# A change to a kernel

A Trainium2 kernel in raw Bass. Each change is traced through the code before it is run; then its result is given, and at the end why.

## The inputs

From the reference program:

~~~python
D_MODEL = 1024
BATCH = 1
SEQ = 512
DEPTH = 2
HEAD_DIM = 64
ROPE_THETA = 10000.0
Q_BLOCK = 128
A_HEADS = 8
A_KV_HEADS = 2
A_WINDOW = 128
B_HEADS = 4
IDX_HEADS = 4
IDX_DIM = 64
IDX_TOPK_MAX = 256
IDX_W_SCALE = (IDX_HEADS * IDX_DIM) ** -0.5
C_HEADS = 4
C_NOPE = 64
C_ROPE = 32
C_V = 64
C_Q_RANK = 256
C_KV_RANK = 128
A_Q = A_HEADS * HEAD_DIM
A_KV = A_KV_HEADS * HEAD_DIM
B_Q = B_HEADS * HEAD_DIM
B_KV = HEAD_DIM
IDX_Q = IDX_HEADS * IDX_DIM
IN_SPLITS = (A_Q, A_KV, A_KV, B_Q, B_KV, B_KV, IDX_Q, IDX_DIM, IDX_HEADS, C_Q_RANK, C_KV_RANK, C_ROPE)
IN_COLS = A_Q + 2 * A_KV + B_Q + 2 * B_KV + IDX_Q + IDX_DIM + IDX_HEADS + C_Q_RANK + C_KV_RANK + C_ROPE
MIX_WIDTH = A_HEADS * HEAD_DIM + B_HEADS * HEAD_DIM + C_HEADS * C_V
N_EXPERTS = 16
N_GROUPS = 4
EXPERTS_PER_GROUP = N_EXPERTS // N_GROUPS
TOP_K = 2
D_EXPERT = 256
DEEPNORM_ALPHA = (2 * DEPTH) ** 0.25
DEEPNORM_BETA = (8 * DEPTH) ** -0.25
LN_EPS = 1e-5
RMS_EPS = 1e-6
N_A_LAYERS = DEPTH // 2
def setup_inputs(seed=0):
    out = dict(first_inputs(seed))
    for name, value in second_inputs(seed + 1).items():
        if name != "x":
            out[name + "_2"] = value
    return out
def setup_inputs(seed=0):
    import zlib
    import numpy as np
    out = dict(_drawn_inputs(seed))
    spreads = {}
    factors = {'attn_sinks': 6.903, 'c_q_norm_g': 8.0, 'c_kv_norm_g': 8.0}
    for name, (base, spread) in spreads.items():
        noise = np.random.default_rng([zlib.crc32(name.encode()), seed]).standard_normal(out[name].shape)
        drawn = base * np.exp(spread * noise) if base else spread * noise
        out[name] = __import__('jax').numpy.asarray(drawn.astype(out[name].dtype))
    for name, factor in factors.items():
        out[name] = (out[name] * factor).astype(out[name].dtype)
    return out
~~~

## The kernel

This version passes the check below. Parts that the changes do not touch are left out, as marked.

~~~python
from contextlib import ExitStack
import numpy as np
import concourse.bass as bass
from concourse import mybir
F32, F32R, I32 = mybir.dt.float32, mybir.dt.float32r, mybir.dt.int32
ALU = mybir.AluOpType
ACT = mybir.ActivationFunctionType
AX = mybir.AxisListType
P, T, D, L = 128, 512, 1024, 2
KD = D // P
NT = T // P
HD = 64
# ... lines 13 to 15 left out
E, TOKG = 16, 4
# ... lines 17 to 41 left out
def build_program(nc, a, out):
    keys_dram = [nc.dram_tensor(f"keys_scratch_{n}", (P, KD * T), F32R, kind="Internal").ap() for n in ("hi", "lo")]
    with ExitStack() as ctx:
        cursor = [(nc.sbuf_base + 63) // 64 * 64]
        def sb(name, shape, dt=F32):
            size = int(np.prod(shape[1:])) * 4
            t = nc.alloc_sbuf_tensor_at(name, shape, dt, offset=cursor[0])
            cursor[0] += (size + 31) // 32 * 32
            assert cursor[0] <= nc.sbuf_usable_end, name
            return t
# ... lines 52 to 57 left out
        xs_hi = sb("xs_hi", [P, KD, T], F32R)
        at_xs_lo = cursor[0]
        xs_lo = sb("xs_lo", [P, KD, T], F32R)
# ... lines 61 to 69 left out
        rstd = sb("rstd", [P, T])
# ... lines 71 to 78 left out
        col = sb("attn_cols", [P, 4, 8])
        region0 = cursor[0]
        tabs, tabc = sb("rope_tab", [P, 2, T]), sb("rope_tab_c", [P, T])
# ... lines 82 to 88 stand in the diff
        region1 = cursor[0]
        heads = sb("heads", [P, N_ROPE, T])
        cfeat = sb("c_feat", [P, 3, T])
# ... lines 92 to 119 left out
        rt, pairs = sb("router_work", [P, 8, 64]), sb("router_pairs", [P, 2, 256])
# ... lines 121 to 157 left out
        gt2 = over(at_sums, "gates_by_slot", [E, SLOTS])
        gates_t = over(at_rstd, "logits", [E, T])
# ... lines 160 to 178 left out
        g_hi, g_lo = (over(at_rot, f"gates_{n}", [P, NT * E], F32R, at) for n, at in (("hi", 2048), ("lo", 2304)))
# ... lines 180 to 182 left out
        FOUR_LO = [w2_lo[:, 0, :], w2_lo[:, 1, :], w_lo[:, 0, 0:W_FULL], w_lo[:, 1, 0:W_FULL]]
        FOUR_BANKS = (0, 1, 5, 6, 7, 4)
        AHEAD = [[F_SIZE[FIRST[q][0]] for q in range(4)], [W_FULL] * 4]
# ... lines 186 to 191 stand in the diff
        w_landed = [sem(f"w_landed{s}") for s in range(RING)]
        w_hi_done = sem("w_hi_done")
        w_split = sem("w_split")
        acc_full = sem("acc_full")
        acc_free = [sem(f"acc_free{b}") for b in range(RING)]
        consts_made = sem("consts_made")
# ... lines 198 to 204 stand in the diff
        act_copied, heads_ready, qc_ready = sem("act_copied"), sem("heads_ready"), sem("qc_ready")
        kr_ready, kr_copied = sem("kr_ready"), sem("kr_copied")
        c_tile, c_hi_done, c_ready = sem("c_tile"), sem("c_hi_done"), sem("c_ready")
# ... lines 208 to 210 left out
        s_full, masked, p_exp, p_norm = sem("s_full"), sem("masked"), sem("p_exp"), sem("p_norm")
        pt_full, pt_copied = sem("pt_full"), sem("pt_copied")
# ... lines 213 to 220 stand in the diff
        group_ready, rank_full, sel_ready = sem("group_ready"), sem("rank_full"), sem("sel_ready")
        xt_full, xt_hi_done, xt_split = sem("x_rows_full"), sem("x_rows_hi_done"), sem("x_rows_split")
        xg_full, xg_by_act, xg_by_dve = sem("x_slots_full"), sem("x_slots_by_act"), sem("x_slots_by_dve")
        g_hi_done, g_split = sem("gates_hi_done"), sem("gates_split")
# ... lines 225 to 291 left out
        def norm_tile(m):
            return (tmp, rot)[m // 2 % 2][:, m % 2, :]
# ... lines 294 to 307 left out
        def hold(eng, sem_, value):
            eng.wait_ge(sem_, value)
            eng.sem_inc(waited, 1)
        block = ctx.enter_context(nc.Block())
        @block.sync
        def _(sp):
# ... lines 314 to 316 left out
            for s in range(2):
                half = slice(s * KD // 2, (s + 1) * KD // 2)
                sp.dma_start(x[:, half, :].rearrange("p k t -> p (k t)"),
                             a["xT"][:, half.start * T:half.stop * T]).then_inc(x_landed[s], 16)
                load(0, s, W_FULL, a["w_in"][4 + FIRST[s][1]])
            for dst, src in ((flat(tabs), a["tab"]), *((t[32 * q:32 * q + 32, :], a["tabc"][r:r + 32, :]) for t, r in ((tabc, 0), (sinc, 32)) for q in range(4)),
                             (mask_a[:, :], a["mask_a"]), (mask_c[:, :], a["mask_c"]), (tri[:, :], a["tri"]),
                             (ident[:, :], a["ident"]), (wr[:, :], a["w_router"]),
# ... lines 325 to 430 left out
        def _(pool):
# ... lines 432 to 436 left out
            def add_up(n0, values=None):
# ... lines 438 to 443 left out
                if values is not None:
                    nc.gpsimd.tensor_tensor(sum1[:, :], sum1[:, :], values[:, KD - 2, :], ALU.add).then_inc(sum_done, 1)
            for l in range(L):
# ... lines 447 to 472 left out
                for st in range(STEPS):
                    pool.wait_ge(dn_hi, 2 * (l * STEPS + st) + 2)
                    nc.gpsimd.tensor_tensor(m_lo[5][:, :], dn_stage[1][:, :], m_hi[5][:, :].bitcast(F32), ALU.subtract).then_inc(dn_lo_pool, 1)
# ... lines 476 to 499 left out
        def _(pe):
            def three(o, lh, ll, rh, rl_, start, stop):
                pe.matmul(o, lh, rh, start=start, stop=False)
                pe.matmul(o, lh, rl_, start=False, stop=False)
                return pe.matmul(o, ll, rh, start=False, stop=stop)
# ... lines 505 to 507 left out
            def first_tile(fill, outs):
                pe.wait_ge(xs_hi_done, 8 * fill + 1)
# ... lines 510 to 512 left out
                pe.wait_ge(xs_ready, 8 * fill + 1)
                for o, hi, _ in outs:
                    pe.matmul(o, hi, xs_lo[:, 0, :], start=False, stop=False)
            def first_pair(jp, ap, fill, banks, meanwhile=None):
                for s in range(2):
                    begin(jp, s, ap, s)
                for k in range(KD):
# ... lines 520 to 524 left out
                    pe.wait_ge(xs_ready, 8 * fill + k + 1)
# ... lines 526 to 530 left out
            def first_four(jp, ap, fill, M3=P, meanwhile=None):
# ... lines 532 to 534 left out
                for k in range(KD):
# ... lines 536 to 541 left out
                    pe.wait_ge(xs_ready, 8 * fill + k + 1)
# ... lines 543 to 548 left out
            def job(jp, s, ap, b, hi, lo, K=KD, M=P, waits=None, before=None, order=None, bank=None):
# ... lines 550 to 571 left out
            def layer_sums(n, n0):
# ... lines 573 to 576 left out
                if n % 2 == 0:
                    pe.wait_ge(sum_done, n + 1)
# ... lines 579 to 585 left out
                if n % 2:
                    pe.wait_ge(sum_done, n + 1)
# ... lines 588 to 590 left out
            def spread_mean(n, b):
                pe.wait_ge(mean_ready, n + 1)
# ... lines 593 to 595 left out
                last.then_inc(mean_out, 1)
# ... lines 597 to 619 left out
            def centred(m, b):
                pe.matmul(ps[:, b, :], ident[:, :], x[:, m, :], start=True, stop=False)
                for q in range(NT):
                    last = pe.matmul(ps[:, b, q * P:q * P + P], small[:, 8 + q:9 + q].to_broadcast([P, P]), ident[:, :],
                                     start=False, stop=q == NT - 1)
                last.then_inc(mean_out, 1)
# ... lines 626 to 721 left out
            def moe(l, c):
# ... lines 723 to 736 left out
                last.then_inc(xt_full, 1)
                for k in range(KD):
# ... lines 739 to 744 left out
                    for i, t in [(i, t) for t in range(NT) for i in range(4)] if k == 0 else [(i, t) for i in range(4) for t in range(NT)]:
                        if k == 0 and i == 0:
                            pe.wait_ge(sel_ready, l * NT + t + 1)
                        s0, n, half = parts_x[i]
# ... lines 749 to 752 left out
                pe.wait_ge(g_split, l + 1)
# ... lines 754 to 782 left out
                def down(st):
# ... lines 784 to 787 left out
                    for i in range(2):
                        pe.wait_ge((dn_lo, dn_lo_pool)[i], st0 + st + 1)
                        for f in range(2):
                            at = slice(f * P, f * P + P)
                            last = three(ps[:, 4 + 2 * (tile % 2) + i, :], ht_hi[:, st % 2, at], ht_lo[:, st % 2, at],
# ... lines 793 to 807 left out
                def back(m, tiles):
                    for i in tiles:
                        if i == NTILES - 1:
                            pe.wait_ge(ys_split, (l + 1) * NTILES)
                        for half in (xg_hi, xg_lo):
                            last = pe.matmul(ps[:, m % 2, :], half[:, i, m * P:m * P + P], selt[:, i, :],
                                             start=i == 0 and half is xg_hi, stop=i == NTILES - 1 and half is xg_lo)
# ... lines 815 to 829 left out
            for l in range(L):
# ... lines 831 to 843 left out
                if l == 0:
                    for s in range(2):
                        job(j, s, c, s, xs_hi, xs_lo, waits=(xs_ready, 0))
                else:
                    first_four(j, c, 2 * l, M3=68)
                for i in range(2 if l == 0 else 4, 17):
                    late = {2: 2, 3: 2}.get(i // 2, 0) if l > 0 else 0
                    job(j + i // 2, i % 2, c + i // 2 - late, i % 2, xs_hi, xs_lo, M={"kr": 64, "vb": 68}.get(FIRST[i][0], P),
# ... lines 852 to 867 left out
                for i in range(4):
                    for k in range(2):
# ... lines 870 to 872 left out
                        last = three(ps[:, UP_BANKS[i], :], w_hi[:, 1, m:m + P], w_lo[:, 1, m:m + P],
# ... lines 874 to 876 left out
                for i in range(2):
# ... lines 878 to 880 left out
                    three(ps[:, UP_BANKS[4 + i], :], w_hi[:, 1, m:m + P], w_lo[:, 1, m:m + P],
                          cs_hi[:, 2, :], cs_lo[:, 2, :], True, True).then_inc(acc_full, 1)
                for i in range(2):
# ... lines 884 to 887 left out
                    for t in (2 * i, 2 * i + 1):
                        last = three(ps[:, UP_BANKS[6 + i], 256 * (t % 2):256 * (t % 2) + 256],
# ... lines 890 to 903 left out
                with_stats(l * 16, lambda m: job(j + 9 + m // 2, m % 2, c + 12 + (m + 1) // 2, 1 - m % 2, xs_hi, xs_lo,
# ... lines 905 to 907 left out
                spread_mean(2 * l, CENTRE)
                centred(0, 4)
# ... lines 910 to 942 stand in the diff
                spread(3 * l + 2, [RB])
                keep_clock(3)
            def first_jobs(name, j, c, hi=xs_hi, lo=xs_lo):
                if name in PAIRED:
                    first_pair(j, c, FILL[name], PAIRED[name], lambda: norm_sums(SQ[name]))
                    spread(NORM[name], [RB])
                    for s in range(2):
                        job(j + 1, s, c, s, hi, lo)
# ... lines 951 to 953 left out
                for s in range(2):
                    job(j + 2, s, c, s, hi, lo, bank=FOUR_BANKS[4 + s])
                for s in range(2):
                    job(j + 3, s, c + 1, s, hi, lo)
            def dense(name):
                j, c, n = JS[name], AS[name], int(name[3])
                first_jobs(name, j, c)
                for g in range(2):
                    with pe.Fori(4 - 4 * g, GK) as i:
                        for s in range(2):
                            job(j + 15 * g + i, s, c + 15 * g + i, s, xs_hi, xs_lo)
                    h_tiles = (h_ready, n * 22 + g * GK)
# ... lines 966 to 977 left out
            def pooling():
                j, c = JS["pool"], AS["pool"]
                first_jobs("pool", j, c)
                with pe.Fori(2, 4) as i:
                    for s in range(2):
                        job(j + i, s, c + i, s, xs_hi, xs_lo)
# ... lines 984 to 987 left out
                with_stats(SQ["pool_out"], lambda m: job(j + 8 + m // 2, m % 2, c + 8 + m // 2, m % 2, xs_hi, xs_lo,
                                                         waits=(xs_ready, FILL["pool_out"] * 8) if m == 0 else None))
# ... lines 990 to 993 left out
            def dilated():
                j, c = JS["dilated"], AS["dilated"]
                def two_pairs(p2):
                    n_rope, n_unit, n_v = L * N_ROPE + p2 * 12, L * UNITS + p2 * 16, p2 * 6
                    for e in range(2):
# ... lines 999 to 1001 left out
                        for i in range(6):
                            hi, lo = (xs_hi, xs_lo) if i < 3 else (ks_hi, ks_lo)
# ... lines 1004 to 1009 left out
                            elif p2 + e > 0 or i > 1:
                                job(jp + i // 2, i % 2, cp + i // 2 - late, i % 2, hi, lo)
# ... lines 1012 to 1039 left out
        def _(act):
            copy = lambda o, i: nc.scalar.activation(o, i, ACT.Copy)
            def split(jp, s, n, free_at=None):
# ... lines 1043 to 1045 left out
                copy(w_hi[:, s, 0:n], stage[:, s, 0:n]).then_inc(w_hi_done, 1)
            def split_first(jp, q, n=W_FULL, free_at=None):
# ... lines 1048 to 1050 left out
                copy(FOUR_HI[q][:, 0:n], stage[:, q % 2, 0:n]).then_inc(w_hi_done, 1)
# ... lines 1052 to 1054 left out
            def take_x(name):
                for m in range(KD):
                    act.wait_ge(x_new, X_NEW[name] + m + 1)
                    t, hi = x[:, m, :], xs_hi[:, m, :]
                    if name == "dilated":
                        t, hi = by_class(t), by_class(hi, True)
                    nc.scalar.activation(hi, t, ACT.Identity, scale=ngain[:, GAIN[name], m:m + 1]).then_inc(xs_hi_done, 1)
                    if name == "ffn3" and m == 0:
                        split_first(JS[name], 3, W_FULL, 2 * AS[name])
                    square(SQ[name] + m, m % 2, x[:, m:m + 1, :])
# ... lines 1065 to 1071 stand in the diff
            def last_layer_norm():
                f = 2 * L
                for m in range(KD):
                    act.wait_ge(tile_ready, 8 * f + m + 1)
                    nc.scalar.activation(x[:, m, :], norm_tile(m), ACT.Identity, bias=lng[:, 3, m:m + 1], scale=lng[:, 2, m:m + 1])
                    nc.scalar.activation(xs_hi[:, m, :], norm_tile(m), ACT.Identity, bias=lng_f[:, 1, m:m + 1],
                                         scale=lng_f[:, 0, m:m + 1]).then_inc(xs_hi_done, 1)
                    act.drain()
                    square(SQ["ffn0"] + m, m % 2, x[:, m:m + 1, :])
            def rotate(c2, b, bank):
                act.wait_ge(acc_full, c2 + 1)
                for h in range(4):
                    last = copy(rot[32 * h:32 * h + 32, b, :], ps[32 * (h ^ 1):32 * (h ^ 1) + 32, bank, :])
                last.then_inc(rot_ready, 1)
            def attend(l):
# ... lines 1087 to 1101 left out
                for n in range(N + 6):
                    if n + 2 < N:
                        exps(n + 2)
                    if n < N:
# ... lines 1106 to 1109 left out
                        copy(probt[:, n % 2, 0:W], ps[:, 4 + n % 2, 0:W]).then_inc(pt_copied, 1)
                    if n - 4 in LAST:
                        B = LAST.index(n - 4)
# ... lines 1113 to 1115 left out
                        copy(xs_hi[:, ba["tiles"], ba["at"]:ba["at"] + P],
                             ps[:, 6 + B % 2, 0:nt * P].rearrange("p (a n) -> p a n", n=P)).then_inc(ot_hi_done, 1)
            def attend_wide(U, c0, hi_of):
# ... lines 1119 to 1125 left out
                def turned(n):
# ... lines 1127 to 1129 left out
                    copy(dprobt[n % 4], turned_bank[:, 0:768]).then_inc(pt_copied, 1)
                exps(0)
                exps(1)
                for p in range(N + 1):
# ... lines 1134 to 1137 left out
                    if p >= 1:
                        act.wait_ge(o_full, o0 + p)
                        copy(hi_of(U[2 * p - 2]), wide_out(p - 1)).then_inc(o_hi_done, 1)
# ... lines 1141 to 1152 left out
            def down_squares(n0, j1, c1, n_w, after, Y=y):
# ... lines 1154 to 1165 left out
                elif after in PAIRED:
# ... lines 1167 to 1170 left out
                elif after == "ffn3":
# ... lines 1172 to 1180 left out
                    split_first(j1 + 3, 2, W_FULL, m6)
                    last_square(1)
                    split_first(j1 + 3, 3, W_FULL, m7)
# ... lines 1184 to 1191 stand in the diff
                def hi(st, u):
                    if u < 4:
                        q = 2 * st + u // 2
                        b = GU_BUFFER[q]
                        act.wait_ge(gu_landed[b], 16 * (l * GU_USES[b] + GU_TURN[q] + 1))
                    else:
                        act.wait_ge(dn_landed[u - 4], 16 * (st0 + st + 1))
                    if st > 0 and u < 4:
                        act.wait_ge(gu_used, gu0 + 4 * (st - 1) + u + 1)
                    if st > 0 and u >= 4:
                        act.wait_ge(dn_used, 2 * (st0 + st - 1) + u - 3)
                    copy(parts(m_hi[u]), staged(st, u)).then_inc(gu_hi if u < 4 else dn_hi, 1)
                def silu(st):
                    act.wait_ge(gu_used, gu0 + 4 * st + 4)
# ... lines 1206 to 1215 stand in the diff
                    act.wait_ge(xg_full, 4 * (l * KD + k) + 1)
# ... lines 1217 to 1222 stand in the diff
                copy(gt2[:, T:SLOTS], ps[0:E, 1, 0:SLOTS - T]).then_inc(gt_copied, 1)
                act.wait_ge(row_full, l + 1)
# ... lines 1225 to 1233 stand in the diff
                    if st + 2 < STEPS:
                        hi(st + 2, 0)
                        hi(st + 2, 1)
                    if st + 2 < STEPS:
                        hi(st + 2, 2)
                    if st + 1 < STEPS:
                        silu(st + 1)
                    if st + 2 < STEPS:
                        hi(st + 2, 3)
                    if st + 1 < STEPS:
                        hi(st + 1, 4)
                        hi(st + 1, 5)
                    if st % 4 == 3:
# ... lines 1247 to 1249 left out
                        copy(xg_hi[:, tile, :], ps[:, b:b + 2, :].rearrange("p b t -> p (b t)")).then_inc(ys_hi_done, 1)
            for m in range(KD):
                if m % 4 == 0:
                    act.wait_ge(x_landed[m // 4], 16)
                copy(xs_hi[:, m, :], x[:, m, :]).then_inc(xs_hi_done, 1)
# ... lines 1255 to 1261 stand in the diff
                def index_relu(n):
                    qt, h = IX[n]
# ... lines 1264 to 1268 left out
                for i in range(17):
# ... lines 1270 to 1276 left out
                    elif i == 15:
                        act.wait_ge(w_landed[1], 16 * (j + 8) + 16)
                        act.wait_ge(acc_full, 2 * c + 16)
                        for to, of in zip(up_pieces(w_hi, True), up_pieces(stage, False)):
                            last = copy(to, of)
                        last.then_inc(w_hi_done, 1)
                    elif i < 15:
# ... lines 1284 to 1288 left out
                    elif kind == "c":
                        act.wait_ge(acc_full, 2 * c + i + 1)
                        copy(cfeat[:, n, :], ps[:, bank, :]).then_inc(c_copied, 1)
                        act.drain().then_inc(acc_free[i % 2], 1)
                    elif kind in ("va", "vb"):
                        N = P if kind == "va" else 68
                        act.wait_ge(acc_full, 2 * c + i + 1)
                        copy(rot[0:N, i % 2, :], ps[0:N, bank, :]).then_inc(v_evacuated, 1)
                        act.drain().then_inc(acc_free[i % 2], 1)
                    for at, m, N, o, turned in ((4, 0, 68, vb, 6), (9, 1, P, va, 5)):
                        if i == at:
                            act.wait_ge(v_turned, 2 * l + m + 1)
                            copy(flat(o), ps[:, turned, 0:NT * N]).then_inc(act_copied, 1)
# ... lines 1302 to 1304 left out
                    if i == 14:
                        for n in range(3):
                            act.wait_ge(c_tile, 3 * l + n + 1)
                            copy(cs_hi[:, n, :], cfeat[:, n, :]).then_inc(c_hi_done, 1)
                for i in range(4):
# ... lines 1310 to 1313 left out
                    copy(to[0:64, h, :], ps[0:64, bank, :]).then_inc(act_copied, 1)
                    copy(to[0:64, h + 1, :], ps[64:128, bank, :]).then_inc(act_copied, 1)
                    act.drain().then_inc(acc_free[(i + 1) % 2], 1)
                for i in range(2):
                    act.wait_ge(acc_full, 2 * c + 24 + i)
                    copy(vc[:, 2 * i:2 * i + 2, :].rearrange("p a b -> p (a b)"), ps[:, UP_BANKS[6 + i], :]).then_inc(act_copied, 1)
# ... lines 1320 to 1329 left out
                copy(gates_t[:, :], ps[0:E, 1, :]).then_inc(logits_copied, 1)
                act.drain().then_inc(acc_free[1], 1)
                act.wait_ge(logits_full, l + 1)
                nc.scalar.activation(rt[:, 1, :], ps[:, STAT, 0:NT * E], ACT.Tanh, scale=0.5).then_inc(r_tanh, 1)
# ... lines 1334 to 1344 left out
            def dense(name, after):
# ... lines 1346 to 1353 left out
                for g in range(2):
                    jg, c_g, n_g = j + 15 * g, c + 15 * g, 22 * n + GK * g
                    i0 = 2 - 2 * g
                    if name == "ffn2" and g == 0:
                        for ms in KEY_TILES:
                            silu_pair(jg + i0, c_g + i0, n_g + i0, W_FULL, W_FULL)
                            for m in ms:
                                act.wait_ge(hk_ready, m + 1)
                                copy(by_class(key_place(m)[0], True), by_class(y[:, m, :])).then_inc(hk_hi_done, 1)
# ... lines 1363 to 1383 left out
            for m in range(8):
# ... lines 1385 to 1388 left out
                copy(po_hi[:, m, :], tmp[:, m % 2, :]).then_inc(k_hi_done, 1)
            for m in range(8):
# ... lines 1391 to 1393 left out
                nc.scalar.activation(xs_hi[:, m, :], ps[:, m % 2, :], ACT.Identity, scale=pgain[:, m:m + 1]).then_inc(xs_hi_done, 1)
# ... lines 1395 to 1402 left out
            for p2 in range(2):
                for e in range(2):
# ... lines 1405 to 1412 left out
                    for i in range(7 if e == 0 else 0):
                        if i < 6:
                            act.wait_ge(acc_full, 2 * cp + 7 + i)
                            copy(rot[:, i % 2, :], ps[:, i % 2, :]).then_inc(v_evacuated, 1)
                            act.drain().then_inc(acc_free[i % 2], 1)
                            split(jp + 4 + i // 2, i % 2, W_FULL, 2 * cp + 7 + i)
                        if i >= 1:
                            act.wait_ge(v_turned, 2 * L + p2 * 6 + i)
                            copy(dv[:, :, P * (i - 1):P * i],
# ... lines 1422 to 1427 left out
        def _(v):
            V = nc.vector
            tt, ts, stt = V.tensor_tensor, V.tensor_scalar, V.scalar_tensor_tensor
            def split(jp, s, n):
                v.wait_ge(w_hi_done, 2 * jp + s + 1)
                tt(w_lo[:, s, 0:n], stage[:, s, 0:n], w_hi[:, s, 0:n].bitcast(F32), ALU.subtract).then_inc(w_split, 1)
            def split_first(jp, q, n=W_FULL):
                v.wait_ge(w_hi_done, 2 * jp + q + 1)
                tt(FOUR_LO[q][:, 0:n], stage[:, q % 2, 0:n], FOUR_HI[q][:, 0:n].bitcast(F32), ALU.subtract).then_inc(w_split, 1)
            def norm_columns(n, kind, n0):
# ... lines 1438 to 1443 left out
                if kind == "ln":
                    ts(mean, ps[:, STAT, 4:8], -1.0 / D, None, ALU.mult)
                    v.drain().then_inc(mean_ready, 1)
                    tt(t[:, 0:4], mean, mean, ALU.mult)
                    v.drain()
                    stt(var[:, 0:4], ps[:, STAT, 0:4], 1.0 / D, t[:, 0:4], ALU.mult, ALU.subtract)
                    v.drain()
                    ts(var[:, 0:4], var[:, 0:4], LN_EPS, None, ALU.add)
                elif kind == "rms":
# ... lines 1453 to 1479 left out
            def low_part(name, m):
                v.wait_ge(xs_hi_done, 8 * FILL[name] + m + 1)
                t, hi, lo = x[:, m, :], xs_hi[:, m, :].bitcast(F32), xs_lo[:, m, :]
                if name == "dilated":
# ... lines 1484 to 1510 stand in the diff
                norm(n, "ln", n0, meanwhile=centre)
                lag = 2
                for i in range(KD + lag):
                    if i < KD:
                        tt(norm_tile(i), src[:, i, :], ps[:, RB, :], ALU.mult).then_inc(tile_ready, 1)
                    if 1 <= i < KD - 1:
                        tt(src[:, i + 1, :], src[:, i + 1, :], ps[:, MB, :], ALU.add)
                    if i >= lag:
# ... lines 1519 to 1521 left out
                        else:
                            v.wait_ge(xs_hi_done, 8 * f + m + 1)
                            tt(xs_lo[:, m, :], x[:, m, :], xs_hi[:, m, :].bitcast(F32), ALU.subtract).then_inc(xs_ready, 1)
# ... lines 1525 to 1538 left out
            def attend(l, rounds):
# ... lines 1540 to 1545 left out
                def mask_scores(n):
# ... lines 1547 to 1554 left out
                    if un["last"] and BA[un["B"]]["sinks"]:
                        s_ = un["B"] % 2
                        v.drain()
                        tt(sink_e[:, s_, :], nmax[:, s_, :], nsink[:, :], ALU.subtract).then_inc(sink_in, 1)
# ... lines 1559 to 1580 left out
                def low(B):
# ... lines 1582 to 1585 left out
                    tt(xs_lo[:, at[0], at[1]], ps[:, 6 + B % 2, 0:nt * P].rearrange("p (a n) -> p a n", n=P),
                       xs_hi[:, at[0], at[1]].bitcast(F32), ALU.subtract).then_inc(ot_split, 1)
                for n in range(2):
                    mask_scores(n)
                for n in range(N + 8):
                    if n + 2 < N:
                        mask_scores(n + 2)
                    if n - 3 in LAST:
                        normalise(LAST.index(n - 3))
                    if n in ROUND_UNITS:
                        top_round(rounds[ROUND_UNITS.index(n)])
                    elif n == 47:
# ... lines 1598 to 1601 left out
                    elif n == 57:
# ... lines 1603 to 1605 left out
                    if n - 6 in LAST:
                        low(LAST.index(n - 6))
            def attend_wide(U, c0, hi_of, lo_of):
# ... lines 1609 to 1625 left out
                for p in range(N + 1):
# ... lines 1627 to 1633 left out
                    if p >= 1:
                        un = U[2 * (p - 1)]
                        v.wait_ge(o_hi_done, d0 // 2 + p)
                        tt(lo_of(un), wide_out(p - 1), hi_of(un).bitcast(F32), ALU.subtract).then_inc(o_split, 1)
# ... lines 1638 to 1644 left out
            def out_tiles(j1, c1, n_w, after, Y, add, tile=None):
# ... lines 1646 to 1658 left out
                elif after == "ffn3":
# ... lines 1660 to 1667 left out
            def router(l):
                v4 = lambda i: rt[:, i, :].rearrange("p (g e) -> p g e", e=TOKG)
                scores, biased, rank, chosen = rt[:, 2, :], rt[:, 3, :], rt[:, 4, :], rt[:, 5, :]
                gh = pairs[:, 0, 64:84]
                ts(scores, rt[:, 1, :], 0.5, 0.5, ALU.mult, ALU.add)
                v.drain()
                tt(biased.rearrange("p (t e) -> p t e", e=E), scores.rearrange("p (t e) -> p t e", e=E),
                   rbias[:, :].unsqueeze(1).to_broadcast([P, NT, E]), ALU.add)
# ... lines 1676 to 1692 left out
                tt(rt[:, 6, :], biased, chosen, ALU.mult)
                v.drain()
                gsum, grank = rt[:, 7, 0:16], rt[:, 7, 16:32]
# ... lines 1696 to 1708 left out
                tt(rt[:, 6, :], scores, chosen, ALU.mult)
                v.drain()
                total, inv = rt[:, 7, 32:36], rt[:, 7, 36:40]
                V.tensor_reduce(total, rt[:, 6, :].rearrange("p (t e) -> p t e", e=E), AX.X, ALU.add)
# ... lines 1713 to 1715 left out
                tt(rt[:, 0, :].rearrange("p (t e) -> p t e", e=E), rt[:, 6, :].rearrange("p (t e) -> p t e", e=E),
                   inv.unsqueeze(2).to_broadcast([P, NT, E]), ALU.mult).then_inc(gates_ready, 1)
            def row_low(l, half, t):
                at = slice(half * T, half * T + T)
                v.wait_ge(xt_hi_done, (2 * l + half) * NT + t + 1)
                tt(xt_lo[:, t, at], ps[:, 4 + t, :], xt_hi[:, t, at].bitcast(F32), ALU.subtract).then_inc(xt_split, 1)
            def slots_of(l, gh):
# ... lines 1723 to 1725 left out
                slot = rt[:, 7, 40:44]
# ... lines 1727 to 1760 left out
            def experts(l):
                gu0, st0 = l * 4 * STEPS, l * STEPS
                gate = rt[:, 4, 0:4 * NTILES]
                def lo(st, u):
                    if u < 4:
                        v.wait_ge(gu_hi, gu0 + 4 * st + u + 1)
                    else:
                        v.wait_ge(dn_hi, 2 * (st0 + st) + 1)
                    tt(parts(m_lo[u]), staged(st, u), parts(m_hi[u]).bitcast(F32), ALU.subtract)\
                        .then_inc(gu_lo if u < 4 else dn_lo, 1)
                def hidden_slot(st):
# ... lines 1772 to 1781 stand in the diff
                    v.wait_ge(xg_full, 4 * (l * KD + k) + 2)
# ... lines 1783 to 1797 stand in the diff
                        .then_inc(ht_split, 1)
                    if st + 2 < STEPS:
                        lo(st + 2, 0)
                        lo(st + 2, 1)
                    if st + 2 < STEPS:
                        lo(st + 2, 2)
                    if st + 1 < STEPS:
                        hidden_slot(st + 1)
                    if st + 2 < STEPS:
                        lo(st + 2, 3)
                    if st + 1 < STEPS:
                        lo(st + 1, 4)
# ... lines 1810 to 1813 left out
                    if st % 4 == 3:
# ... lines 1815 to 1817 left out
                        tt(xg_lo[:, tile, :], ps[:, b:b + 2, :].rearrange("p b t -> p (b t)"), xg_hi[:, tile, :].bitcast(F32),
                           ALU.subtract).then_inc(ys_split, 1)
            def scale_gate(ap, bank=0):
                v.wait_ge(acc_full, 2 * ap + 1)
                tt(tmp[:, 0, :], ps[:, bank, :], rstd[:, :], ALU.mult).then_inc(acc_free[0], 1)
                v.drain().then_inc(gate_scaled, 1)
            def hidden(ap, n, k, bank=1):
                v.drain()
                v.wait_ge(acc_full, 2 * ap + 2)
                tt(hh[:, :], ps[:, bank, :], rstd[:, :], ALU.mult).then_inc(acc_free[1], 1)
# ... lines 1828 to 1834 left out
                tt(hs_lo[:, bass.ds(k, 1), :], h3, hs_hi[:, bass.ds(k, 1), :].bitcast(F32), ALU.subtract).then_inc(h_ready, 1)
            v.sem_inc(w_split, RING)
            for b in range(RING):
                v.sem_inc(acc_free[b], 1)
            v.sem_inc(place_free, 1)
            v.sem_inc(sq_used, 2)
            v.sem_inc(tile_ready, KD)
            for m in range(KD):
                v.wait_ge(xs_hi_done, m + 1)
                tt(xs_lo[:, m, :], x[:, m, :], xs_hi[:, m, :].bitcast(F32), ALU.subtract).then_inc(xs_ready, 1)
# ... lines 1845 to 1852 stand in the diff
                j, c = l * JL, l * AL
                v.wait_ge(layer_landed, l * 48 + 48)
# ... lines 1855 to 1876 left out
                for i in range(17):
# ... lines 1878 to 1884 left out
                    elif kind == "c":
                        v.wait_ge(c_copied, 3 * l + n + 1)
# ... lines 1887 to 1892 left out
                    elif kind == "kr":
# ... lines 1894 to 1906 left out
                    if i == 14:
                        for n in range(3):
                            v.wait_ge(c_hi_done, 3 * l + n + 1)
                            tt(cs_lo[:, n, :], cfeat[:, n, :], cs_hi[:, n, :].bitcast(F32), ALU.subtract).then_inc(c_ready, 1)
# ... lines 1911 to 1937 left out
                v.wait_ge(r_tanh, l + 1)
# ... lines 1939 to 1947 left out
            def statistics(name):
# ... lines 1949 to 1952 left out
                V.tensor_copy(rstd[:, :], ps[:, RB, :])
# ... lines 1954 to 2059 left out
            def keys_input(ms):
                for m in ms:
                    stt(y[:, m, :], x[:, m, :], ngain[:, GAIN["keys"], m:m + 1], rstd[:, :], ALU.mult, ALU.mult).then_inc(hk_ready, 1)
                for m in ms:
                    v.wait_ge(hk_hi_done, m + 1)
                    hi, lo = key_place(m)
                    tt(by_class(lo, True), by_class(y[:, m, :]), by_class(hi, True).bitcast(F32), ALU.subtract).then_inc(hk_split, 1)
# ... lines 2067 to 2073 left out
            def pooled_low(m):
                v.wait_ge(k_hi_done, m + 1)
                tt(po_lo[:, m, :], tmp[:, m % 2, :], po_hi[:, m, :].bitcast(F32), ALU.subtract).then_inc(k_ready, 1)
            for m in range(KD):
# ... lines 2078 to 2082 left out
                tt(u0[:, 16:16 + T], ps[:, PAIRED["pool"][m] if m < 2 else m % 2, :], rstd[:, :], ALU.mult).then_inc(acc_free[m % 2], 1)
# ... lines 2084 to 2097 left out
                tt(t[:, 0:16], t[:, 0:16], u0[:, 16:32], ALU.subtract).then_inc(c_tile, 1)
            pooled_low(KD - 1)
            for m in range(KD):
                split(j + 5 + m // 2, m % 2, 2 * P if m < 6 else W_FULL)
                v.wait_ge(xs_hi_done, 8 * FILL["pool_out"] + m + 1)
                stt(xs_lo[:, m, :], ps[:, m % 2, :], pgain[:, m:m + 1], xs_hi[:, m, :].bitcast(F32), ALU.mult, ALU.subtract)\
                    .then_inc(xs_ready, 1)
# ... lines 2105 to 2177 left out
def lay_out(i):
# ... lines 2179 to 2182 left out
    for l in range(L):
# ... lines 2184 to 2196 left out
        rows = [wo[64 * h:64 * h + 64] for t in range(4) for h in (t, 4 + t)]
# ... lines 2198 to 2240 left out
~~~

## The check

Each version is built for the chip and then run in the instruction-level simulator with its race detector on. The run must end, and the outputs must be finite and agree with the reference within bounds. A version can fail by a data race, a semaphore race, a deadlock, NaN or inf, wrong values, a read of memory that it has not written, or a refusal by the build. The simulator fills memory that was never written with NaN and refuses most reads of bytes that still belong to an earlier tile.

## Change 1, to the kernel above

~~~diff
--- before.py
+++ after.py
@@ -82,7 +82,6 @@
         mask_a, mask_c = sb("mask_a", [P, 2 * P]), sb("mask_c", [P, T])
         tri = sb("ties", [P, 16])
         wr = sb("w_router", [P, KD * E])
-        wr_hi, wr_lo = sb("w_router_hi", [P, KD * E], F32R), sb("w_router_lo", [P, KD * E], F32R)
         rbias = sb("router_bias", [P, E])
         nsink, cg, lng = sb("neg_sinks", [P, 8]), sb("c_gain", [P, 3]), sb("ln_gain", [P, 4, KD])
         lng_f = sb("ln_gain_next", [P, 2, KD])
@@ -186,6 +185,7 @@
         ps = ctx.enter_context(nc.psum_tensor("ps", [P, 8, T], F32))
         STAT, RB, MB, CENTRE = 2, 3, 4, 0
         UP_BANKS = (5, 6, 7, 3, 4, 1, 0, 5)
+        MEANS = 5
         sem = lambda name: ctx.enter_context(nc.semaphore(name))
         const_landed, layer_landed, late_landed = sem("const_landed"), sem("layer_landed"), sem("late_landed")
         mask_landed = sem("mask_landed")
@@ -198,7 +198,7 @@
         tile_ready, xs_hi_done, xs_ready = sem("tile_ready"), sem("xs_hi_done"), sem("xs_ready")
         sq_ready, sq_used = sem("squares_ready"), sem("squares_used")
         mean_out = sem("mean_taken_out")
-        sum_done, mean_ready, routed = sem("sum_of_values_done"), sem("mean_ready"), sem("tile_routed")
+        sum_done, mean_ready = sem("sum_of_values_done"), sem("mean_ready")
         x_new, x_landed = sem("x_new"), [sem(f"x_landed{s}") for s in range(2)]
         stat_in, stat_full, rstd_ready, rb_full = sem("stat_in"), sem("stat_full"), sem("rstd_ready"), sem("rb_full")
         rot_ready = sem("rot_ready")
@@ -213,8 +213,8 @@
         o_full, o_hi_done, o_split = sem("o_full"), sem("o_hi_done"), sem("o_split")
         sink_in, sink_done, rows_ready = sem("sink_in"), sem("sink_done"), sem("rows_ready")
         ot_full, ot_hi_done, ot_split = sem("o_turned_full"), sem("o_turned_hi_done"), sem("o_turned_split")
-        h_ready, c_copied, wr_hi_done = sem("h_ready"), sem("c_copied"), sem("w_router_hi")
-        wr_ready, r_tanh, gates_ready = sem("w_router_ready"), sem("router_tanh"), sem("gates_ready")
+        h_ready, c_copied = sem("h_ready"), sem("c_copied")
+        r_tanh, gates_ready = sem("router_tanh"), sem("gates_ready")
         gu_landed = [sem(f"gate_up_landed{i}") for i in range(3)]
         dn_landed = [sem(f"down_landed{i}") for i in range(2)]
         dc_made, gid_ready = sem("dispatch_consts_made"), sem("group_of_tile_ready")
@@ -910,33 +910,23 @@
                 spread(3 * l + 1, [RB])
                 centred(2, 5)
                 centred(4, 6)
-                centred(5, 7)
                 def rows(k):
                     for t in range(NT):
                         last = pe.transpose(ps[:, 4 + t, (k % 4) * P:(k % 4) * P + P], x[:, k, t * P:t * P + P], ident[:, :])
                     return last
-                pe.wait_ge(wr_ready, 1)
                 pe.wait_ge(acc_free[1], c + 17)
                 for k in range(KD):
-                    if k < 2:
-                        pe.wait_ge(tile_ready, 8 * (2 * l + 1) + 2 * k + 1)
-                        centred(6 + k, 4 + k)
-                    pe.wait_ge(xs_ready, l * 16 + 8 + k + 1)
-                    last = three(ps[0:E, 1, :], wr_hi[:, k * E:k * E + E], wr_lo[:, k * E:k * E + E],
-                                 xs_hi[:, k, :], xs_lo[:, k, :], k == 0, k == KD - 1)
-                    if k < KD - 1:
-                        last.then_inc(routed, 1)
-                    if k == KD - 2:
-                        pe.wait_ge(tile_ready, 8 * (2 * l + 1) + KD)
-                        rows(0)
-                        rows(1)
+                    pe.wait_ge(xs_hi_done, l * 16 + 8 + k + 1)
+                    last = pe.matmul(ps[0:E, 1, :], wr[:, k * E:k * E + E], x[:, k, :], start=k == 0, stop=k == KD - 1)
                 last.then_inc(acc_full, 1)
-                rows(2)
-                rows(3).then_inc(xt_full, 1)
+                rows(0)
                 hold(pe, logits_copied, l + 1)
                 for t in range(NT):
                     last = pe.transpose(ps[:, STAT, t * E:t * E + E], gates_t[:, t * P:t * P + P], ident[0:E, 0:E])
                 last.then_inc(logits_full, 1)
+                for k in range(1, 4):
+                    last = rows(k)
+                last.then_inc(xt_full, 1)
                 moe(l, c)
                 spread_mean(2 * l + 1, MB)
                 keep_clock(1)
@@ -1065,7 +1055,7 @@
             def layer_norm(f, g):
                 for m in range(KD):
                     act.wait_ge(tile_ready, 8 * f + m + 1)
-                    for o in (x[:, m, :], xs_hi[:, m, :]):
+                    for o in (x[:, m, :], xs_hi[:, m, :]) if f % 2 == 0 else (x[:, m, :],):
                         last = nc.scalar.activation(o, norm_tile(m), ACT.Identity, bias=lng[:, g + 1, m:m + 1],
                                                     scale=lng[:, g, m:m + 1])
                     last.then_inc(xs_hi_done, 1)
@@ -1184,8 +1174,6 @@
             def rows_high(l, half):
                 act.wait_ge(xt_full, 2 * l + half + 1)
                 for t in range(NT):
-                    if half == 0 and t in (0, 3):
-                        act.wait_ge(routed, l * (KD - 1) + (1 if t == 0 else KD - 1))
                     copy(xt_hi[:, t, half * T:half * T + T], ps[:, 4 + t, :]).then_inc(xt_hi_done, 1)
             def moe(l):
                 gu0, st0 = l * 4 * STEPS, l * STEPS
@@ -1206,10 +1194,6 @@
                     nc.scalar.activation(sg_slot[:, st % 2, :].rearrange("p (f n) -> p f n", f=2), gate_or_up(st, 0), ACT.Silu).then_inc(silu_done, 1)
                 act.preload_act_table(ACT.Silu)
                 rows_high(l, 1)
-                for u in range(3):
-                    hi(0, u)
-                act.wait_ge(gates_ready, l + 1)
-                copy(g_hi[:, :], rt[:, 0, :]).then_inc(g_hi_done, 1)
                 by_tile = lambda ap: ap.rearrange("p (a n) -> p a n", n=P)
                 for k in range(KD):
                     b, at = 4 * (k % 2), slice(k * P, k * P + P)
@@ -1217,6 +1201,11 @@
                     copy(xg_hi[:, 0:NT, at], by_tile(ps[:, b, :])).then_inc(xg_by_act, 1)
                     act.wait_ge(xg_full, 4 * (l * KD + k) + 4)
                     copy(xg_lo[:, NT:NTILES, at], by_tile(ps[:, b + 3, 0:SLOTS - T])).then_inc(xg_by_act, 1)
+                    if k < 3:
+                        hi(0, k)
+                    if k == 3:
+                        act.wait_ge(gates_ready, l + 1)
+                        copy(g_hi[:, :], rt[:, 0, :]).then_inc(g_hi_done, 1)
                 hi(0, 3)
                 act.wait_ge(gt_full, l + 1)
                 copy(gt2[:, 0:T], ps[0:E, 0, :])
@@ -1225,9 +1214,10 @@
                 copy(slot_row[:, :], ps[:, 3, :]).then_inc(row_copied, 1)
                 hi(0, 4)
                 hi(0, 5)
-                for u in range(4):
+                for u in range(3):
                     hi(1, u)
                 silu(0)
+                hi(1, 3)
                 for st in range(STEPS):
                     act.wait_ge(ht_full, st0 + st + 1)
                     copy(ht_hi[:, st % 2, :], ps[:, 2 + st % 2, 0:256]).then_inc(ht_hi_done, 1)
@@ -1255,7 +1245,6 @@
                 if m % 4 == 3:
                     split(0, m // 4, W_FULL)
             act.wait_ge(const_landed, 256)
-            copy(wr_hi[:, :], wr[:, :]).then_inc(wr_hi_done, 1)
             for l in range(L):
                 j, c = l * JL, l * AL
                 act.preload_act_table(ACT.Exp)
@@ -1484,27 +1473,30 @@
                     t, hi, lo = by_class(t), by_class(hi, True), by_class(lo, True)
                 stt(lo, t, ngain[:, GAIN[name], m:m + 1], hi, ALU.mult, ALU.subtract).then_inc(xs_ready, 1)
             def attention_norm(n, f, n0):
-                by_tensor = (0, 2, 4, 5, 6, 7)
+                by_tensor = (0, 2, 4)
                 def centre():
-                    v.wait_ge(mean_out, n // 3 * KD + 1)
+                    v.wait_ge(mean_out, n // 3 * MEANS + 1)
                     for m in (1, 3):
                         tt(x[:, m, :], x[:, m, :], ps[:, CENTRE, :], ALU.add)
                     v.drain()
                 norm(n, "ln", n0, meanwhile=centre)
                 V.tensor_copy(rstd[:, :], ps[:, RB, :])
                 v.drain()
-                for i in range(KD + 3):
+                for i in range(KD):
+                    if i >= 4:
+                        v.wait_ge(xs_hi_done, 8 * f + i - 3)
                     if i in by_tensor:
-                        v.wait_ge(mean_out, n // 3 * KD + by_tensor.index(i) + 2)
-                        tt(norm_tile(i), ps[:, 4 + by_tensor.index(i) % 4, :], rstd[:, :], ALU.mult).then_inc(tile_ready, 1)
-                    elif i < KD:
+                        v.wait_ge(mean_out, n // 3 * MEANS + by_tensor.index(i) + 2)
+                        tt(norm_tile(i), ps[:, 4 + by_tensor.index(i), :], rstd[:, :], ALU.mult).then_inc(tile_ready, 1)
+                    else:
                         tt(norm_tile(i), x[:, i, :], rstd[:, :], ALU.mult).then_inc(tile_ready, 1)
-                    if i >= 3:
-                        v.wait_ge(xs_hi_done, 8 * f + i - 2)
-                        tt(xs_lo[:, i - 3, :], x[:, i - 3, :], xs_hi[:, i - 3, :].bitcast(F32), ALU.subtract).then_inc(xs_ready, 1)
+                    if i + 2 in (5, 6, 7):
+                        tt(x[:, i + 2, :], x[:, i + 2, :], ps[:, CENTRE, :], ALU.add)
+                        v.drain()
+                v.sem_inc(xs_ready, KD)
             def layer_norm(n, f, src, n0, last=False):
                 def centre():
-                    v.wait_ge(mean_out, n // 3 * KD + KD)
+                    v.wait_ge(mean_out, n // 3 * MEANS + MEANS)
                     for m in range(2):
                         tt(src[:, m, :], src[:, m, :], ps[:, MB, :], ALU.add)
                     v.drain()
@@ -1772,10 +1764,6 @@
                     v.wait_ge(silu_done, st0 + st + 1)
                     by_f = lambda t: t[:, st % 2, :].rearrange("p (f n) -> p f n", f=2)
                     stt(by_f(h_slot), by_f(sg_slot), gate[:, st:st + 1], gate_or_up(st, 1), ALU.mult, ALU.mult).then_inc(h_done, 1)
-                v.wait_ge(g_hi_done, l + 1)
-                tt(g_lo[:, :], rt[:, 0, :], g_hi[:, :].bitcast(F32), ALU.subtract).then_inc(g_split, 1)
-                for u in range(3):
-                    lo(0, u)
                 by_tile = lambda ap: ap.rearrange("p (a n) -> p a n", n=P)
                 for k in range(KD):
                     b, at = 4 * (k % 2), slice(k * P, k * P + P)
@@ -1783,15 +1771,21 @@
                     ts(xg_lo[:, 0:NT, at], by_tile(ps[:, b + 1, :]), 1.0, None, ALU.mult).then_inc(xg_by_dve, 1)
                     v.wait_ge(xg_full, 4 * (l * KD + k) + 3)
                     ts(xg_hi[:, NT:NTILES, at], by_tile(ps[:, b + 2, 0:SLOTS - T]), 1.0, None, ALU.mult).then_inc(xg_by_dve, 1)
+                    if 1 <= k <= 3:
+                        lo(0, k - 1)
+                    if k == 4:
+                        v.wait_ge(g_hi_done, l + 1)
+                        tt(g_lo[:, :], rt[:, 0, :], g_hi[:, :].bitcast(F32), ALU.subtract).then_inc(g_split, 1)
                 lo(0, 3)
                 v.wait_ge(gs_full, l + 1)
                 V.tensor_reduce(gate.rearrange("p (a j) -> p a j", j=4),
                                 ps[:, 2, 0:NTILES * E].rearrange("p (a g j) -> p a j g", g=4, j=4), AX.X, ALU.add)
                 v.drain()
                 lo(0, 4)
-                for u in range(4):
+                for u in range(3):
                     lo(1, u)
                 hidden_slot(0)
+                lo(1, 3)
                 for st in range(STEPS):
                     v.wait_ge(ht_hi_done, st0 + st + 1)
                     tt(ht_lo[:, st % 2, :], ps[:, 2 + st % 2, 0:256], ht_hi[:, st % 2, :].bitcast(F32), ALU.subtract)\
@@ -1845,8 +1839,6 @@
                 if m % 4 == 3:
                     split(0, m // 4, W_FULL)
             v.wait_ge(const_landed, 256)
-            v.wait_ge(wr_hi_done, 1)
-            tt(wr_lo[:, :], wr[:, :], wr_hi[:, :].bitcast(F32), ALU.subtract).then_inc(wr_ready, 1)
             for name in ("ffn0_out", "ffn1_out", "ffn2_out", "ffn3_out"):
                 ts(ngain[:, GAIN[name], :], ngain[:, GAIN[name], :], 0.5, None, ALU.mult)
             for l in range(L):
~~~

### Trace

1. The hunks in order.
 - `wr_hi`, `wr_lo` go. That frees 2 × 128 × 4 = 1024 bytes per partition below `region1`.
 - `MEANS = 5` is new. Semaphores `routed`, `wr_hi_done` and `wr_ready` go.
 - PE: `centred(5,7)`, `centred(6,4)`, `centred(7,5)` go. The router becomes one F32 matmul per k into `ps[0:E,1,:]` from `wr` and `x`. `rows(0)` comes before the logits hold, `rows(1..3)` and `xt_full` after it.
 - ACT: `layer_norm` writes only x for odd f. `rows_high` loses its `routed` waits. `hi(0,0..2)` and the g_hi copy move into the k loop. `hi(1,3)` follows `silu(0)`. The wr_hi copy goes.
 - DVE: `attention_norm` is reworked, with tensor tiles 0,2,4, in-place adds for 5,6,7, no xs_lo, and `sem_inc(xs_ready, KD)`. `lo(0,0..2)` and g_lo move into the k loop. `lo(1,3)` follows `hidden_slot(0)`. The wr_lo subtract goes.

2. Counts of `mean_out`. Per layer, PE gives `spread_mean(2*l, CENTRE)` 1, three `centred` 2,3,4, and `spread_mean(2*l+1, MB)` 5. DVE, n = 3l+1: `centre` waits 5l+1; tiles 0,2,4 wait 5l+2, 5l+3, 5l+4. `layer_norm` waits 5l+5. For l=1 these are 6; 7,8,9; 10. They match the increments.

3. Is each of the eight tiles centred exactly once? Tiles 0,2,4 come from banks 4,5,6, and PE wrote `centred(0,4)`, `(2,5)`, `(4,6)`: index 0,1,2 gives banks 4,5,6. Tiles 1,3 are added in `centre`, with a drain. At i=3 x[5] is added, at i=4 x[6], at i=5 x[7], each with `v.drain()` behind it. Tile 5 is read at i=5, 6 at i=6, 7 at i=7. Each is added once, before its read, and drained between.

4. Who else reads x[5..7] while DVE adds to them? PE's column sums read the x tiles, but `mean_ready` and the mean spread follow from those sums, and PE waits `sum_done` for the Pool part. The remaining `centred` calls read x[0], x[2], x[4] only. ACT overwrites x[m] only after `tile_ready` 8f+m+1, whose increment sits on the multiply that reads x[m] or the bank. For tile 4 that multiply comes after `mean_out`, so PE has finished with x[4]. ACT at m and DVE's add at i+2 touch different tiles.

5. Norm tile slots. `norm_tile(i)` has four places: tmp 0,1 and rot 0,1. i=4 reuses the place of 0 and waits `xs_hi_done` 8f+1; i=7 waits 8f+4, place 3. ACT's single activation for odd f still carries `last.then_inc(xs_hi_done, 1)` and is the reader of that place. Tiles 0..3 need no ACT progress, so there is no cycle. In ACT's expression the conditional governs the whole iterable, giving a pair for even f and a one-element tuple for odd f. `last` is always bound.

6. The router matmul. PE waits `l*16+8+k+1` = 8(2l+1)+k+1 on `xs_hi_done`, exactly ACT's m=k write of x. `wr` is [P,128]; the slice is [128,16], the moving operand is [128,512] F32, and the output is 512 fp32 columns, one bank. `start` at k=0 clears the bits once, and the rest accumulate. `centred` already multiplies x by F32 operands. Who orders the DMA of `wr` before PE, now that `wr_ready` is gone? ACT and DVE both keep `wait_ge(const_landed, 256)` before the layer loop, and the x tile PE waits for is made behind those waits. Precision is plain fp32, not poorer than the three-term split.

7. Banks. `rows(0)` writes banks 4..7 after the k=7 wait, so DVE's reads of 4,5,6 have fed `tile_ready` and ACT. DVE's last CENTRE read (bank 0, i=5) is drained before tile 7, and `moe` uses bank 0 only later. Bank 1 keeps the `acc_free[1]` wait. During the norm PE writes bank 1 while DVE reads 0, 4, 5, 6: different banks. `gates_t` lies on rstd; ACT writes it after `acc_full`, which follows tile 7, DVE's last rstd read.

8. `xs_ready`. The norm formerly gave eight increments, now `v.sem_inc(xs_ready, KD)` gives eight. It is a sequencer instruction and may fire before the last multiply finishes. Printed waits on fill 2l+1 were PE's router ones, now removed. The next fill needs 16(l+1)+k+1, which still requires the real subtracts. At that time nobody reads xs_lo of this fill. An unprinted waiter cannot be checked.

9. `rows_high` without `routed`. PE no longer reads xs in the router. `xt_full` comes after all four rows in PE order, and matmuls complete in program order. Could the late `xt_full` deadlock? PE: `acc_full`, rows(0), wait `logits_copied`, transposes, rows(1..3), `xt_full`. ACT printed: gates_t copy, wait `logits_full`, tanh. There is no cycle, provided `rows_high(l, 0)` stands behind the copy; its call is in lines left out.

10. The k loop. ACT at k=0,1,2 ends with `hi(0,k)`, at k=3 waits `gates_ready`; DVE's router gives that before `experts`. DVE at k=1,2,3 runs `lo(0,0..2)`, needing gu_hi gu0+1,2,3, given at ACT k=0,1,2. At k=4 it waits `g_hi_done`, given at ACT k=3. ACT's waits in the loop are on PE, DMA and `gates_ready`. PE's k+2 needs both engines' k, so every edge points backwards. PE waits `g_split` only after its k loop. `hi(0,3)` and `lo(0,3)` keep the u order, so the gu_hi and gu_lo values mean the same units.

11. Moving g_hi later. It reads `rt[:, 0, :]` and writes bytes at `at_rot` + 2048. Norm tiles in rot are finished with by then. The slot copies `slot_row` and `gt2` stay after it. Other overlays of rot are left out.

12. Stage 1. ACT: hi(1,0..2), silu(0), hi(1,3). `silu(0)` waits gu_used gu0+4, as `hi(1,3)` does. DVE: lo(1,2), hidden_slot(0) waiting `silu_done`, lo(1,3). ACT gives silu before hi(1,3), in the same order. PE's stage-0 products need only the stage-0 units, so gu_used gu0+4 is reachable. The steady loop already has this order.

13. Space shrinks. Places after `wr` move down by 1024 bytes, a multiple of 32. Any overlay from `region0` that ended exactly before `region1` would now run 1024 bytes into `heads`; those definitions are left out.

14. Weighing. No printed line gives a fault. The riskiest new access is PE's read of `x[:, k, :]` and `wr` in the router, closed by `pe.wait_ge(xs_hi_done, l * 16 + 8 + k + 1)`. What remains are the unseen overlays and the unseen place of `rows_high(l, 0)`. The forecast is that the version passes.

Verdict before the run: it passes the check (chance of passing: 85 in 100).

### Result

The version passed the check. It also gave the right result on a Trainium2 chip.

## Why change 1 passed

A near version failed with a data race:

~~~text
RaceCondition: Single-core race (core 0)
WRITE(tmp_59) without proper synchronization with prior op READ(tmp_59) which is Activation instruction #267, but this WRITE is only synchronized with Activation instructions through #266.
Prior Instruction I-14991 : ACT Activation wait:S[tile_ready]>=9 out=[dt.float32@x_49_set:[[4096, 128], [1, 512]]] in=[dt.float32@tmp_59_set:[[1024, 128], [1, 512]], dt.float32@ln_gain_76_set+8:[[32, 128], [1, 1]], dt.float32@ln_gain_76_set:[[32, 128], [1, 1]], 0] func=ActivationFunctionType.Identity  update:S[xs_hi_done]++1
[cut]
~~~

From that version to this one:

~~~diff
--- before.py
+++ after.py
@@ -1484,4 +1484,6 @@
                 v.drain()
                 for i in range(KD):
+                    if i >= 4:
+                        v.wait_ge(xs_hi_done, 8 * f + i - 3)
                     if i in by_tensor:
                         v.wait_ge(mean_out, n // 3 * MEANS + by_tensor.index(i) + 2)
~~~

The place most easily broken is the reuse of the norm places. `norm_tile(m)` is `(tmp, rot)[m // 2 % 2][:, m % 2, :]`: four places for eight tiles, so tile 4 overwrites tile 0's half of `tmp`.

In the kernel before the change, the low-part code guarded this. At i = 3, `v.wait_ge(xs_hi_done, 8 * f + i - 2)` asked for 8f+1 before the multiply of tile 4. The change removes the low parts and that wait with them.

The new `if i >= 4: v.wait_ge(xs_hi_done, 8 * f + i - 3)` restores the same thresholds: 8f+1 before tile 4, up to 8f+4 before tile 7. For odd f, ACT's one remaining activation reads the place and carries the `xs_hi_done` increment, so the wait covers the read.

The near version lacks only that wait. Its message names ACT's read of `tmp_59`, with wait `tile_ready` >= 9, which is 8f+m+1 for f = 1, m = 0, and output `x_49`. The unordered write is likely DVE's multiply for tile 4; the message does not name it. It is ordered only through Activation #266, one short of the reader, #267.

The rule comes from the message and the code: a write into a reused buffer whose last reader is on another engine needs a wait that covers that reader's completion. The chip gave the right result for this version; the near version on the chip is not run.

The trace in hindsight. The forecast was right. Step 5 decided it: it mapped the four places, took 8f+1 for tile 4 and 8f+4 for tile 7, and tied both to ACT's increment. Those recount correctly, as do the `mean_out` values 6; 7, 8, 9; 10 in step 2. Step 14 named the router's read of `x` and `wr` as the riskiest access, whereas the near version failed at the place reuse of step 5.

Steps 8, 9, 10, 11 and 13 rested partly on left-out lines: an unseen `xs_ready` waiter, the place of `rows_high(l, 0)`, PE's bank waits in the slot loop, other overlays of `rot`, and overlays from `region0`. The pass settles these doubts for this program in the simulator; the chip's right result shows no harm there.

To carry over. When a change removes a computation whose wait also held back the reuse of a rotating buffer, map the places by index and check that some remaining wait covers the last reader before the first reuse, with the same threshold.
